# A change to a kernel

A Trainium2 kernel in raw Bass. Each change is traced through the code before it is run; then its result is given, and at the end why.

## The inputs

From the reference program:

~~~python
D_MODEL = 1024
BATCH = 1
SEQ = 512
DEPTH = 1
CHUNK = 64
EPS = 1e-6
ROPE_THETA = 10000.0
NEG_INF = -1e30
ATT_HEADS = 8
ATT_KV_HEADS = 2
ATT_HEAD_DIM = D_MODEL // ATT_HEADS
WINDOW = 128
WINDOW_CHUNKS = WINDOW // CHUNK
RET_HEADS = D_MODEL // 256
RET_QK_DIM = 256
RET_V_DIM = 512
PEER_HEADS = 8
N_KEYS = 128
N_EXPERTS = N_KEYS * N_KEYS
PEER_QUERY_DIM = 256
PEER_TOPK = 16
PEER_TOKEN_BLOCK = 128
PLE_DIM = 256
ATT_Q_W = ATT_HEADS * ATT_HEAD_DIM
ATT_KV_W = ATT_KV_HEADS * ATT_HEAD_DIM
RET_QK_W = RET_HEADS * RET_QK_DIM
RET_V_W = RET_HEADS * RET_V_DIM
IN_SPLITS = (ATT_Q_W, ATT_KV_W, ATT_KV_W, RET_QK_W, RET_QK_W, RET_V_W, RET_V_W, D_MODEL, D_MODEL)
IN_W = sum(IN_SPLITS)
kernel_name = "hybrid_swa_retention_peer_block"
_drawn_inputs = setup_inputs
def setup_inputs(seed: int = 0) -> dict:
    key = jax.random.key(seed)
    ks = jax.random.split(key, 20)
    f32 = jnp.float32
    nrm = lambda k, shape, scale: jax.random.normal(k, shape, f32) * scale
    gain = lambda k, shape: 1.0 + 0.02 * jax.random.normal(k, shape, f32)
    return {
        "x": nrm(ks[0], (BATCH, SEQ, D_MODEL), 1.0),
        "p": nrm(ks[1], (DEPTH, BATCH, SEQ, PLE_DIM), 1.0),
        "mix_norm": gain(ks[2], (DEPTH, D_MODEL)),
        "w_in": nrm(ks[3], (DEPTH, D_MODEL, IN_W), D_MODEL ** -0.5),
        "attn_sinks": nrm(ks[4], (DEPTH, ATT_HEADS), 1.0),
        "w_o_att": nrm(ks[5], (DEPTH, ATT_Q_W, D_MODEL), ATT_Q_W ** -0.5),
        "w_o_ret": nrm(ks[6], (DEPTH, RET_V_W, D_MODEL), RET_V_W ** -0.5),
        "w_out": nrm(ks[7], (DEPTH, D_MODEL, D_MODEL), D_MODEL ** -0.5),
        "ffn_norm": gain(ks[8], (DEPTH, D_MODEL)),
        "w_peer_query": nrm(ks[9], (DEPTH, D_MODEL, PEER_HEADS * PEER_QUERY_DIM), D_MODEL ** -0.5),
        "peer_sub_keys": nrm(ks[10], (DEPTH, 2, N_KEYS, PEER_QUERY_DIM // 2), (PEER_QUERY_DIM // 2) ** -0.5),
        "peer_down": nrm(ks[11], (DEPTH, N_EXPERTS, D_MODEL), D_MODEL ** -0.5),
        "peer_up": nrm(ks[12], (DEPTH, N_EXPERTS, D_MODEL), PEER_HEADS ** -0.5),
        "ple_norm": gain(ks[13], (DEPTH, D_MODEL)),
        "w_ple_gate": nrm(ks[14], (DEPTH, D_MODEL, D_MODEL), D_MODEL ** -0.5),
        "w_ple_proj": nrm(ks[15], (DEPTH, PLE_DIM, D_MODEL), PLE_DIM ** -0.5),
        "final_norm": gain(ks[16], (D_MODEL,)),
    }
def setup_inputs(seed=0):
    import zlib
    import numpy as np
    out = dict(_drawn_inputs(seed))
    spreads = {}
    factors = {'attn_sinks': 8.0, 'ple_norm': 38.508, 'final_norm': 8.173}
    for name, (base, spread) in spreads.items():
        noise = np.random.default_rng([zlib.crc32(name.encode()), seed]).standard_normal(out[name].shape)
        drawn = base * np.exp(spread * noise) if base else spread * noise
        out[name] = __import__('jax').numpy.asarray(drawn.astype(out[name].dtype))
    for name, factor in factors.items():
        out[name] = (out[name] * factor).astype(out[name].dtype)
    return out
~~~

## The kernel

This version passes the check below. Parts that the changes do not touch are left out, as marked.

~~~python
from contextlib import ExitStack
import numpy as np
import concourse.bass as bass
from concourse import mybir
F32 = mybir.dt.float32
F32R = mybir.dt.float32r
BF16 = mybir.dt.bfloat16
U32 = mybir.dt.uint32
ALU = mybir.AluOpType
ACT = mybir.ActivationFunctionType
AX_X = mybir.AxisListType.X
D, S, CHUNK, EPS = 1024, 512, 64, 1e-6
AH, AKV, ADH = 8, 2, 128
RH, RDK, RDV = 4, 256, 512
PH, NKEY, TOPK = 8, 128, 16
PLE = 256
NEG = -1e30
P = 128
KT = D // P
TT = S // P
# ... lines 21 to 28 left out
UW = 1024
RAW = 4
RING = 8
def weight_units():
    u = []
    for i in range(RH + 1):
# ... lines 35 to 38 left out
        if i < RH:
            u += [("rv", 4 * i + c) for c in range(4)] + [("rg", 4 * i + c) for c in range(4)]
    u += [("gr", m) for m in range(KT)]
    u += [("ak", 0), ("ak", 1), ("av", 0), ("av", 1)]
    u += [("aq", h) for h in range(AH)]
    for m in range(KT):
# ... lines 45 to 62 stand in the diff
        if i < RH:
            o += [("rq", 2 * i), ("rq", 2 * i + 1), ("rk", 2 * i), ("rk", 2 * i + 1)]
        if i > 0:
            o += [("wor", i - 1, m) for m in range(KT)]
        if i < RH:
            o += [("rv", i, t) for t in range(TT)] + [("rg", i, t) for t in range(TT)]
    o += [("gr", m) for m in range(KT)]
    o += [("ak", 0), ("ak", 1)] + [("av", t) for t in range(TT)]
    o += [("aq", h) for h in range(AH)]
    for m in range(KT):
# ... lines 73 to 79 stand in the diff
OUT = {k: n for n, k in enumerate(projection_outputs())}
LAST_UNIT = {}
for _k in OUT:
    if _k[0] in ("rv", "rg"):
        LAST_UNIT[_k] = UNIT[(_k[0], 4 * _k[1] + 3)]
    elif _k[0] == "wor":
# ... lines 86 to 105 stand in the diff
        def sem(name):
            return ctx.enter_context(nc.semaphore(name))
        xT = sb("xT", [P, KT, S])
        raw = sb("raw", [P, RAW, UW])
        w_hi = sb("w_hi", [P, RING, UW], F32R)
        w_lo = sb("w_lo", [P, RING, UW], F32R)
        h_hi = sb("h_hi", [P, KT, S], F32R)
        h_lo = sb("h_lo", [P, KT, S], F32R)
        b_hi = sb("b_hi", [P, KT, S], F32R)
        b_lo = sb("b_lo", [P, KT, S], F32R)
        small = sb("small", [P, SMALL])
        ident, swap, ones = small[:, 0:128], small[:, 128:256], small[:, 256:384]
        iota = small[:, 384:512]
# ... lines 119 to 123 left out
        def cut(at, n):
            assert at + n <= SCRATCH, (at, n)
            return scr[:, at:at + n]
        def cut3(at, a, b):
            return cut(at, a * b).rearrange("p (a b) -> p a b", a=a)
# ... lines 129 to 149 left out
        rope_a = cut3(11776, 2, S)
        mask = cut(12800, 1024).rearrange("p (t k) -> p t k", t=TT)
        smax, negmax, psum4, esink, rden = (misc[:, 48 + 4 * n:52 + 4 * n] for n in range(5))
        s12 = cut(5632, 2048).rearrange("p (m t k) -> p m t k", m=4, t=TT)
        taken = cut(7680, 256)
        cand = cut(7936, 256)
# ... lines 156 to 187 stand in the diff
        rope_r_landed, rope_a_landed, p_landed = sem("rope_r_landed"), sem("rope_a_landed"), sem("p_landed")
        decay_landed = [sem("decay_landed0"), sem("decay_landed1")]
        sq_ready, sq_used, ss_done = sem("sq_ready"), sem("sq_used"), sem("ss_done")
        ms_ready, rms_ready = sem("ms_ready"), sem("rms_ready")
        normed_ready, h_hi_ready, h_ready = sem("normed_ready"), sem("h_hi_ready"), sem("h_ready")
        x_ready = sem("x_ready")
        tile_ready, tile_free = sem("tile_ready"), sem("tile_free")
        rot_ready = sem("rot_ready")
        rs_done, rs_ready = sem("rs_done"), sem("rs_ready")
        rv_ready, rg_ready = sem("rv_ready"), sem("rg_ready")
        y_done, var_ready, std_ready, gn_done = sem("y_done"), sem("var_ready"), sem("std_ready"), sem("gn_done")
        tr_done, b_hi_ready, b_ready = sem("tr_done"), sem("b_hi_ready"), sem("b_ready")
        yacc_ready = sem("yacc_ready")
        swap_done, arot_done = sem("swap_done"), sem("arot_done")
        av_ready, sc_done, sc_read = sem("av_ready"), sem("sc_done"), sem("sc_read")
        max_ready, exp_ready, p_ready = sem("max_ready"), sem("exp_ready"), sem("p_ready")
        pt_done, pT_ready, pv_done = sem("pt_done"), sem("pT_ready"), sem("pv_done")
        ks_done, s12_ready, s12_free = sem("ks_done"), sem("s12_ready"), sem("s12_free")
        qp_ready = sem("qp_ready")
        top_ready, gexp_ready, sel_ready, selT_done = sem("top_ready"), sem("gexp_ready"), sem("sel_ready"), sem("selT_done")
        oh_ready, oh_used, stage_ready = sem("oh_ready"), sem("oh_used"), sem("stage_ready")
        gate_written = [sem("gate_written0"), sem("gate_written1")]
# ... lines 210 to 225 stand in the diff
        def _(sp):
            sp.dma_start(xT[:, :, :], xT_d).then_inc(x_landed, 16)
            sp.dma_start(small[:, :], small_d).then_inc(small_landed, 16)
            for s in range(RAW):
                sp.dma_start(raw[:, s, :], w_d[s]).then_inc(landed[s], 16)
            with sp.Fori(1, NU // RAW) as r:
                for s in range(RAW):
                    sp.wait_ge(lo_done, RAW * r + (s - RAW + 1))
                    sp.dma_start(raw[:, s, :], w_rounds[s][r]).then_inc(landed[s], 16)
            for u in range(NU // RAW * RAW, NU):
                sp.wait_ge(lo_done, u - RAW + 1)
# ... lines 237 to 242 left out
        def _(pool):
# ... lines 244 to 246 left out
            with pool.Fori(0, NU // RING) as r:
                for s in range(RING):
                    pool.wait_ge(hi_done, RING * r + (s + 1))
                    lower(s).then_inc(lo_done, 1)
            for u in range(NU // RING * RING, NU):
                pool.wait_ge(hi_done, u + 1)
                lower(u % RING).then_inc(lo_done, 1)
        @block.scalar
        def _(sc):
            ahead = [0]
            tiles = [0]
# ... lines 258 to 265 stand in the diff
                    upper(ahead[0], ahead[0] % RING)
                    ahead[0] += 1
            def output(key):
                whole = key[0] in ("rv", "rg", "av")
                run_ahead(LAST_UNIT[key] + (0 if whole else 4))
                wait_output(sc, key)
                return proj_bank(key)
            def to_tile(key, func):
                src = output(key)
# ... lines 275 to 278 left out
                ins = nc.scalar.activation(tile2[:, z % 2, :], src, func)
                ins.then_inc(tile_ready, 1)
                sc.wait_ge(tile_ready, z + 1)
                sc.sem_inc(free_of(key), 1)
            def norm(r, ready):
                for k in range(KT):
                    ready(k)
                    n = KT * r + k
                    if n >= 2:
                        sc.wait_ge(sq_used, n - 1)
                    nc.scalar.activation(sq[:, k % 2, :], xT[:, k, :], ACT.Square).then_inc(sq_ready, 1)
                sc.wait_ge(ms_ready, r + 1)
                nc.scalar.activation(rrms, rrms, ACT.Sqrt).then_inc(rms_ready, 1)
            def norm_upper(r):
                for k in range(KT):
                    sc.wait_ge(normed_ready, KT * r + k + 1)
                    nc.scalar.activation(h_hi[:, k, :], normed[:, k % 2, :], ACT.Copy).then_inc(h_hi_ready, 1)
# ... lines 296 to 303 left out
            for i in range(RH + 1):
# ... lines 305 to 314 left out
                if i < RH:
# ... lines 316 to 321 left out
                        sc.sem_inc(free_of(("rv", i, t)), 1)
                    for t in range(TT):
                        src = output(("rg", i, t))
                        nc.scalar.activation(r_g[:, t, :], src, ACT.Silu).then_inc(rg_ready, 1)
                        sc.wait_ge(rg_ready, TT * i + t + 1)
                        sc.sem_inc(free_of(("rg", i, t)), 1)
# ... lines 328 to 336 left out
            for t in range(TT):
                src = output(("av", t))
                nc.scalar.activation(a_v[:, t, :], src[:, 0:AKV * ADH], ACT.Copy).then_inc(av_ready, 1)
                sc.wait_ge(av_ready, t + 1)
                sc.sem_inc(free_of(("av", t)), 1)
            for i in range(AH + 4):
# ... lines 343 to 351 left out
                if 0 <= i - 3 < AH:
# ... lines 353 to 356 left out
                    nc.scalar.activation(a_pT.rearrange("p t b q -> p (t b q)"),
                                         bank[:, 5:7, :].rearrange("p a b -> p (a b)"), ACT.Copy).then_inc(pT_ready, 1)
                if 0 <= i - 4 < AH:
                    h = i - 4
                    sc.wait_ge(pv_done, h + 1)
                    nc.scalar.activation(b_hi[:, h, :], bank[:, 7, :], ACT.Copy).then_inc(b_hi_ready, 1)
            for m in range(KT):
                to_tile(("ga", m), ACT.Sigmoid)
            run_ahead(UNIT[("woa", KT - 1)] + 4)
            wait_output(sc, ("woa", KT - 1))
            for m in range(KT):
                sc.wait_ge(yacc_ready, RH * KT + m + 1)
# ... lines 369 to 375 stand in the diff
            def key_scores(m):
                sc.wait_ge(ks_done, m + 1)
                if m >= 4:
                    sc.wait_ge(s12_free, m - 3)
                nc.scalar.activation(s12[:, m % 4].rearrange("p t k -> p (t k)"), bank[:, 2 + m % 2, :],
                                     ACT.Copy).then_inc(s12_ready, 1)
            for m in range(2 * PH):
                src = output(("pq", m))
                if m >= 2:
                    sc.wait_ge(ks_done, m - 1)
                nc.scalar.activation(tile2[:, m % 2, :], src, ACT.Copy).then_inc(qp_ready, 1)
                sc.wait_ge(qp_ready, m + 1)
                sc.sem_inc(free_of(("pq", m)), 1)
# ... lines 389 to 471 stand in the diff
                    sc.wait_ge(wgt_ready, NKEY)
# ... lines 473 to 479 stand in the diff
            for m in range(KT):
                to_tile(("pg", m), ACT.Sigmoid)
            norm(3, lambda k: sc.wait_ge(x_ready, KT + k + 1))
        @block.tensor
        def _(pe):
            def mm3(out, a_hi, a_lo, c_hi, c_lo, first, last):
                nc.tensor.matmul(out, a_hi, c_hi, start=first, stop=False)
                nc.tensor.matmul(out, a_hi, c_lo, start=False, stop=False)
                return nc.tensor.matmul(out, a_lo, c_hi, start=False, stop=last)
            def bank_free(key):
# ... lines 490 to 496 stand in the diff
                s = u % RING
                for k in range(kt):
                    o = k * width + at
# ... lines 500 to 508 stand in the diff
                assert s + nu <= RING
                for t, key in enumerate(keys):
                    bank_free(key)
                    o = proj_bank(key)[:, 0:nu * P]
                    for k in range(KT):
                        ins = mm3(o, h_hi[:, k, P * t:P * t + P], h_lo[:, k, P * t:P * t + P],
# ... lines 515 to 522 stand in the diff
                    ins = nc.tensor.matmul(bank[:, 7, :], ones, sq[:, k % 2, :], start=k == 0, stop=k == KT - 1)
                    ins.then_inc(sq_used, 1)
            pe.wait_ge(small_landed, 16)
            norm(0)
            pe.wait_ge(h_ready, KT)
            for i in range(RH + 1):
# ... lines 529 to 531 left out
                if i > 0:
                    pe.wait_ge(gn_done, TT * i)
                    for c in range(4):
# ... lines 535 to 537 left out
                        for t in range(TT):
                            ins = nc.tensor.transpose(bank[:, 6 + c % 2, P * t:P * t + P],
                                                      r_g[:, t, P * c:P * c + P], ident)
                        ins.then_inc(tr_done, 1)
# ... lines 542 to 548 stand in the diff
                    if i > 0:
                        pe.wait_ge(gn_done, TT * i)
                    for j in range(TT):
                        for c in range(2):
                            ins = nc.tensor.matmul(bank[:, 2 + j, 0:S - P * j], r_k[:, c, P * j:P * j + P],
                                                   r_q[:, c, P * j:S], start=c == 0, stop=c == 1)
                        ins.then_inc(rs_done, 1)
# ... lines 556 to 558 left out
                    for t in range(TT):
                        for j in range(t + 1):
                            o = S_AT[j] + P * (t - j)
                            ins = nc.tensor.matmul(bank[:, 2 + t, :], r_s[:, o:o + P], r_v[:, j, :],
                                                   start=j == 0, stop=j == t)
                        ins.then_inc(y_done, 1)
            for m in range(KT):
                columns(("gr", m), h_hi, h_lo)
            def swap_halves(r, z):
# ... lines 568 to 570 left out
                nc.tensor.matmul(bank[:, 2, :], swap, tile2[:, z % 2, :], start=True, stop=True).then_inc(swap_done, 1)
# ... lines 572 to 577 left out
            for i in range(AH + 4):
# ... lines 579 to 582 left out
                if 0 <= i - 2 < AH:
# ... lines 584 to 588 left out
                    for t in range(TT):
# ... lines 590 to 594 left out
                        else:
                            ins = nc.tensor.matmul(o, q, a_k[:, kv, P * (t - 1):P * (t + 1)], start=True, stop=True)
                    ins.then_inc(sc_done, 1)
                if 0 <= i - 3 < AH:
# ... lines 599 to 602 left out
                    for t in range(TT):
                        for b in range(2):
                            o = ((t % 2) * 2 + b) * P
                            ins = nc.tensor.transpose(bank[:, 5 + t // 2, o:o + P],
                                                      a_s[:, h % 2, t, P * b:P * b + P], ident)
                    ins.then_inc(pt_done, 1)
                if 0 <= i - 4 < AH:
# ... lines 610 to 615 left out
                    for t in range(TT):
                        for b in range(2):
                            if t == 0 and b == 0:
                                continue
                            ins = nc.tensor.matmul(bank[:, 7, P * t:P * t + P], a_v[:, t - 1 + b, P * kv:P * kv + P],
                                                   a_pT[:, t, b, :], start=b == 0 or t == 0, stop=b == 1)
                    ins.then_inc(pv_done, 1)
# ... lines 623 to 632 left out
            def key_scores(m):
# ... lines 634 to 636 left out
                for t in range(TT):
                    ins = nc.tensor.matmul(bank[:, 2 + m % 2, P * t:P * t + P], tile2[:, m % 2, P * t:P * t + P],
                                           sub_keys[:, m % 2, :], start=True, stop=True)
                ins.then_inc(ks_done, 1)
            for m in range(2 * PH):
                columns(("pq", m), h_hi, h_lo)
# ... lines 643 to 714 stand in the diff
                columns(("pg", m), h_hi, h_lo)
            norm(3)
        @block.vector
        def _(ve):
            steps = [0]
            tiles = [0]
            def step(ins):
                steps[0] += 1
                ins.then_inc(dve_step, 1)
                ve.wait_ge(dve_step, steps[0])
            counts = {}
            def mark(ins, signal):
                counts[signal.name] = counts.get(signal.name, 0) + 1
                ins.then_inc(signal, 1)
                ve.wait_ge(signal, counts[signal.name])
            tt, ts, stt = nc.vector.tensor_tensor, nc.vector.tensor_scalar, nc.vector.scalar_tensor_tensor
# ... lines 731 to 735 left out
            def norm(r):
                norm_scale(r)
                hb = {0: 0, 1: 2 * KT, 2: 3 * KT}[r]
                for k in range(KT):
                    mark(stt(out=normed[:, k % 2, :], in0=xT[:, k, :], scalar=gains[:, r, k:k + 1], in1=rrms,
                        op0=ALU.mult, op1=ALU.mult), normed_ready)
                    ve.wait_ge(h_hi_ready, hb + k + 1)
                    mark(tt(h_lo[:, k, :], normed[:, k % 2, :], h_hi[:, k, :].bitcast(F32), ALU.subtract), h_ready)
# ... lines 744 to 884 left out
            ve.wait_ge(s12_ready, 2 * PH)
# ... lines 886 to 891 left out
            for half, dst in ((0, row_s), (1, col_s)):
# ... lines 893 to 897 left out
                for t in range(TT):
                    step(tt(pick, posf[:, t].unsqueeze(3).to_broadcast([P, PH, TOPK, TOPK]),
                            iota[:, 0:TOPK].unsqueeze(1).unsqueeze(1).to_broadcast([P, PH, TOPK, TOPK]), ALU.is_equal))
                    step(tt(pick, pick, idxf[:, t, half::2, :].unsqueeze(2).to_broadcast([P, PH, TOPK, TOPK]), ALU.mult))
                    step(nc.vector.tensor_reduce(dst[:, t].rearrange("p (h k) -> p h k", h=PH), pick, AX_X, ALU.add))
            ve.sem_inc(sel_ready, 1)
            ve.wait_ge(selT_done, 1)
            def flat(x):
# ... lines 906 to 969 stand in the diff
                ve.wait_ge(pproj_ready, m + 1)
                step(tt(prod, z, pproj[:, m, :], ALU.mult))
                ve.sem_inc(tile_free, 1)
                mark(tt(xT[:, m, :], xT[:, m, :], prod, ALU.add), x_ready)
# ... lines 974 to 1001 left out
def kernel(**inputs):
# ... lines 1003 to 1010 left out
    down = a["peer_down"][0].reshape(P, NKEY, KT, P).transpose(1, 3, 2, 0).reshape(NKEY, P, UW)
    up = a["peer_up"][0].reshape(P, NKEY, D).transpose(1, 0, 2)
    pp = a["w_ple_proj"][0].reshape(2, P, 2, 4 * P).transpose(2, 1, 0, 3).reshape(2, P, UW)
# ... lines 1014 to 1023 left out
    for n, (kind, i) in enumerate(UNITS):
# ... lines 1025 to 1042 left out
~~~

## The check

Each version is built for the chip and then run in the instruction-level simulator with its race detector on. The run must end, and the outputs must be finite and agree with the reference within bounds. A version can fail by a data race, a semaphore race, a deadlock, NaN or inf, wrong values, a read of memory that it has not written, or a refusal by the build. The simulator fills memory that was never written with NaN and refuses most reads of bytes that still belong to an earlier tile.

## Change 1, to the kernel above

~~~diff
--- before.py
+++ after.py
@@ -45,18 +45,16 @@
         u += [("ga", m), ("woa", m)]
     u += [("out", m) for m in range(KT)]
     u += [("pq", m) for m in range(2 * PH)]
-    u += [("dn", 0), ("dn", 1)]
-    for g in range(NKEY // 2):
-        if g + 1 < NKEY // 2:
-            u += [("dn", 2 * g + 2), ("dn", 2 * g + 3)]
-        u += [("up", 2 * g), ("up", 2 * g + 1)]
+    u += [("dn", e) for e in range(NKEY)]
+    u += [("up", e) for e in range(NKEY)]
     u += [("pp", 0), ("pp", 1)]
     u += [("pg", m) for m in range(KT)]
     return u
 UNITS = weight_units()
 NU = len(UNITS)
 UNIT = {k: n for n, k in enumerate(UNITS)}
-DN0 = UNIT[("dn", 0)]
+DN0, UP0 = UNIT[("dn", 0)], UNIT[("up", 0)]
+LEAD = 5
 def projection_outputs():
     o = []
     for i in range(RH + 1):
@@ -73,7 +71,6 @@
         o += [("ga", m), ("woa", m)]
     o += [("out", m) for m in range(KT)]
     o += [("pq", m) for m in range(2 * PH)]
-    o += [("z", e) for e in range(NKEY)]
     o += [("pp", m) for m in range(KT)]
     o += [("pg", m) for m in range(KT)]
     return o
@@ -86,20 +83,31 @@
         LAST_UNIT[_k] = UNIT[("wor", 4 * _k[1] + _k[2] // 2)]
     elif _k[0] == "av":
         LAST_UNIT[_k] = UNIT[("av", 1)]
-    elif _k[0] == "z":
-        LAST_UNIT[_k] = UNIT[("dn", _k[1])]
     elif _k[0] == "pp":
         LAST_UNIT[_k] = UNIT[("pp", _k[1] // 4)]
     else:
         LAST_UNIT[_k] = UNIT[_k]
+USED_AT = {}
+for _k, _n in OUT.items():
+    if _k[0] in ("rv", "rg"):
+        _units = range(LAST_UNIT[_k] - 3, LAST_UNIT[_k] + 1)
+    elif _k[0] == "av":
+        _units = range(LAST_UNIT[_k] - 1, LAST_UNIT[_k] + 1)
+    else:
+        _units = [LAST_UNIT[_k]]
+    for _u in _units:
+        USED_AT[_u] = _n
 S_AT = [0, 512, 896, 1152]
 SMALL = 808
 SCRATCH = 15104
 TG = 32
 NTG = S // TG
 JQ = 4
+STEP = 8
+FIRST_Z = 6
 def block_program(nc, xT_d, w_d, small_d, rope_r_d, decay_d, rope_a_d, mask_d, pT_d, out_d):
     gate_d = nc.dram_tensor("gate_scratch", (NTG, P, NKEY * TG), F32, kind="Internal").ap()
+    act_d = nc.dram_tensor("act_scratch", (NKEY // 2, P, 2 * S), F32, kind="Internal").ap()
     with ExitStack() as ctx:
         def sb(name, shape, dt=F32):
             return ctx.enter_context(nc.sbuf_tensor(name, shape, dt))
@@ -156,32 +164,30 @@
         val = cut(9216, 1024).rearrange("p (t m k) -> p t m k", t=TT, m=2 * PH)
         idx = cut(10240, 1024).bitcast(U32).rearrange("p (t m k) -> p t m k", t=TT, m=2 * PH)
         idxf = cut(11264, 1024).rearrange("p (t m k) -> p t m k", t=TT, m=2 * PH)
-        top = cut(12288, 512).rearrange("p (t h k) -> p t h k", t=TT, h=PH)
-        pos = cut(12800, 512).bitcast(U32).rearrange("p (t h k) -> p t h k", t=TT, h=PH)
-        posu = cut(13312, 512).bitcast(U32).rearrange("p (t h k) -> p t h k", t=TT, h=PH)
-        posf = cut(13824, 512).rearrange("p (t h k) -> p t h k", t=TT, h=PH)
+        top = cut(2048, 512).rearrange("p (t h k) -> p t h k", t=TT, h=PH)
+        pos = cut(2560, 512).bitcast(U32).rearrange("p (t h k) -> p t h k", t=TT, h=PH)
+        posu = cut(3072, 512).bitcast(U32).rearrange("p (t h k) -> p t h k", t=TT, h=PH)
+        posf = cut(3584, 512).rearrange("p (t h k) -> p t h k", t=TT, h=PH)
         pick = cut(0, 2048).rearrange("p (h k j) -> p h k j", h=PH, k=TOPK)
         row_s = cut(6144, 512).rearrange("p (t n) -> p t n", t=TT)
         col_s = cut(6656, 512).rearrange("p (t n) -> p t n", t=TT)
         gate_s = cut(7168, 512).rearrange("p (t n) -> p t n", t=TT)
         gsum = misc[:, 72:104]
         stage = cut(0, 8192).rearrange("p (b j t) -> p b j t", b=2, t=TG)
-        rowT, colT, g1, g2, g3 = (cut(8192 + 512 * n, S).rearrange("p (g c) -> p g c", g=NTG) for n in range(5))
-        gfull = cut(10752, S)
-        gpart = cut(11264, 256).bitcast(BF16)
-        onehot = cut(11776, 2048).bitcast(BF16).rearrange("p (b q n k) -> p b q n k", b=2, q=4, n=4)
-        iota_b = cut(13824, 64).bitcast(BF16)
+        rowT, colT, gateT = (cut(8192 + 512 * n, S).rearrange("p (g c) -> p g c", g=NTG) for n in range(3))
+        onehot = cut(9728, 2048).rearrange("p (b q n k) -> p b q n k", b=2, q=4, n=2)
+        act = cut3(13056, 4, S)
         gates = cut(0, 4096).rearrange("p (b g j t) -> p b g j t", b=2, g=NTG, j=JQ)
-        act = cut3(4096, 2, S)
-        wgt = cut3(5120, 2, S)
-        pT = cut3(14080, 2, S)
+        acts = cut(4096, 4096).rearrange("p (b j t) -> p b j t", b=2, j=JQ)
+        wgt = cut3(8192, 2, S)
+        pT = cut3(11776, 2, S)
         pproj = cut3(0, KT, S)
         final = cut3(0, KT, S)
         bank = ctx.enter_context(nc.psum_tensor("bank", [P, 8, 512], F32))
         landed = [sem(f"landed{i}") for i in range(RAW)]
         hi_done = sem("hi_done")
         lo_done = sem("lo_done")
-        unit_used = sem("unit_used")
+        z_done = sem("z_done")
         proj_done = sem("proj_done")
         proj_free = [sem("proj_free0"), sem("proj_free1")]
         x_landed, small_landed = sem("x_landed"), sem("small_landed")
@@ -210,16 +216,29 @@
         gate_landed = [sem("gate_landed0"), sem("gate_landed1")]
         act_ready, wgt_ready, wgt_hi_ready, wgt_split = sem("act_ready"), sem("wgt_ready"), sem("wgt_hi_ready"), sem("wgt_split")
         up_done, up_added = sem("up_done"), sem("up_added")
+        act_written = [sem("act_written0"), sem("act_written1")]
+        acts_landed = [sem("acts_landed0"), sem("acts_landed1")]
         p_hi_ready, p_split, pproj_ready = sem("p_hi_ready"), sem("p_split"), sem("pproj_ready")
         final_ready, stored = sem("final_ready"), sem("stored")
         dve_step = sem("dve_step")
         block = ctx.enter_context(nc.Block())
         w_rounds = w_d[0:NU // RAW * RAW].rearrange("(r s) p n -> s r p n", s=RAW)
-        gate_quads = gate_d.rearrange("g p n -> p g n")
+        gate_quads = gate_d.rearrange("g p (i b n) -> b i p g n", b=2, n=JQ * TG)
+        act_quads = act_d.rearrange("(i b a) p n -> b i p a n", b=2, a=2)
+        gate_pairs = gate_d.rearrange("(i b) p n -> b i p n", b=2)
+        act_pairs = act_d.rearrange("(i a) p n -> a i p n", a=STEP // 2)
         def proj_bank(key):
             return bank[:, OUT[key] % 2, :]
         def wait_output(eng, key):
             eng.wait_ge(proj_done, OUT[key] + 1)
+        def wait_used(eng, u):
+            kind, e = UNITS[u]
+            if kind == "dn":
+                eng.wait_ge(z_done, e + 1)
+            elif kind == "up":
+                eng.wait_ge(up_done, e + 1)
+            else:
+                eng.wait_ge(proj_done, USED_AT[u] + 1)
         def free_of(key):
             return proj_free[OUT[key] % 2]
         @block.sync
@@ -258,8 +277,8 @@
             def upper(u, u_mod):
                 s = u_mod % RAW
                 sc.wait_ge(landed[s], 4 * (u - s) + 16)
-                if not isinstance(u, int) or u >= RING:
-                    sc.wait_ge(unit_used, u - (RING - 1))
+                if isinstance(u, int) and u >= RING:
+                    wait_used(sc, u - RING)
                 nc.scalar.activation(w_hi[:, u_mod, :], raw[:, s, :], ACT.Copy).then_inc(hi_done, 1)
             def run_ahead(u):
                 while ahead[0] <= min(u, NU - 1):
@@ -369,7 +388,6 @@
                 nc.scalar.activation(h_hi[:, m, :], yacc[:, m, :], ACT.Copy).then_inc(h_hi_ready, 1)
             run_ahead(UNIT[("out", KT - 1)])
             norm(1, lambda k: sc.wait_ge(x_ready, k + 1))
-            norm_upper_base = 2
             for k in range(KT):
                 sc.wait_ge(normed_ready, KT + k + 1)
                 nc.scalar.activation(h_hi[:, k, :], normed[:, k % 2, :], ACT.Copy).then_inc(h_hi_ready, 1)
@@ -389,83 +407,96 @@
                 if m > 0:
                     key_scores(m - 1)
             key_scores(2 * PH - 1)
+            run_ahead(DN0 + LEAD - 1)
+            def gelu(i, c):
+                e = STEP * i + c
+                u = DN0 + LEAD + e
+                if isinstance(i, int) and i == 0:
+                    upper(u, u % RING)
+                else:
+                    sc.wait_ge(z_done, e - (RING - LEAD - 1))
+                    upper(u, (DN0 + LEAD + c) % RING)
+                sc.wait_ge(z_done, e + 1)
+                if c % 2 == 0 and not (isinstance(i, int) and STEP * i + c < 4):
+                    sc.wait_ge(act_written[c // 2 % 2], 32 * i + 16 * (c // 4))
+                nc.scalar.activation(act[:, c % 4, :], bank[:, c % 2, :], ACT.Gelu_apprx_tanh).then_inc(act_ready, 1)
+                if c % 2 == 1:
+                    sc.wait_ge(act_ready, e + 1)
+                    sc.dma_start(act_pairs[c // 2][i], act[:, c % 4 - 1:c % 4 + 1, :].rearrange("p a t -> p (a t)")).then_inc(
+                        act_written[c // 2 % 2], 16)
+            def move_gates(j, q):
+                b = q // (TG // 4)
+                if q % (TG // 4) == 0 and not isinstance(j, int):
+                    sc.wait_ge(gate_written[b], 16 * j)
+                sc.wait_ge(oh_used, 16 * j + (q + 1))
+                t = 4 * (q % (TG // 4))
+                nc.scalar.activation(stage[:, b, :, t:t + 4].rearrange("p j t -> p t j"),
+                                     bank[:, 2 + q % 4, :].rearrange("p (t j) -> p t j", t=4),
+                                     ACT.Copy).then_inc(stage_ready, 1)
+                if q % (TG // 4) == TG // 4 - 1:
+                    sc.wait_ge(stage_ready, 16 * j + (q + 1))
+                    sc.dma_start(gate_pairs[b][j], stage[:, b].rearrange("p j t -> p (j t)")).then_inc(gate_written[b], 16)
+            def gelu_turn(i):
+                for c in range(STEP):
+                    gelu(i, c)
+            def read_back(i, b):
+                sc.dma_start(gates[:, b].rearrange("p g j t -> p g (j t)"), gate_quads[b][i]).then_inc(gate_landed[b], 16)
+                for par in range(2):
+                    sc.wait_ge(act_written[par], 32 * i + 16 * (b + 1))
+                sc.dma_start(acts[:, b].rearrange("p (a j) t -> p a (j t)", a=2), act_quads[b][i]).then_inc(acts_landed[b], 16)
+            def gate_turn(j):
+                for c in range(STEP):
+                    gelu(j + (FIRST_Z + 1), c)
+                    move_gates(j, 2 * c)
+                    move_gates(j, 2 * c + 1)
+            gelu_turn(0)
+            gelu_turn(1)
             sc.wait_ge(top_ready, 1)
             nc.scalar.activation(gate_s.rearrange("p t n -> p (t n)"), gate_s.rearrange("p t n -> p (t n)"),
                                  ACT.Exp).then_inc(gexp_ready, 1)
-            run_ahead(DN0 + 5)
-            def move_gates(it):
-                for b in range(2):
-                    sc.wait_ge(gate_written[b], 16 * it)
-                    for q in range(TG // 4):
-                        n = 16 * it + (8 * b + q)
-                        sc.wait_ge(oh_used, n + 1)
-                        nc.scalar.activation(stage[:, b, :, 4 * q:4 * q + 4].rearrange("p j t -> p t j"),
-                                             bank[:, 2 + q % 4, :].rearrange("p (t j) -> p t j", t=4),
-                                             ACT.Copy).then_inc(stage_ready, 1)
-                    sc.wait_ge(stage_ready, 16 * it + (8 * b + 8))
-                    sc.dma_start(gate_pairs[b][it], stage[:, b].rearrange("p j t -> p (j t)")).then_inc(gate_written[b], 16)
-            gate_pairs = gate_d.rearrange("(i b) p n -> b i p n", b=2)
-            with sc.Fori(0, NTG // 2) as it:
-                move_gates(it)
-            for b in range(2):
-                sc.wait_ge(gate_written[b], 16 * (NTG // 2))
-            def read_gates(quad, b):
-                nc.scalar.dma_start(gates[:, b].rearrange("p g j t -> p g (j t)"), quad).then_inc(gate_landed[b], 16)
-            def gate_src(q):
-                return gate_quads[:, :, q * JQ * TG:(q + 1) * JQ * TG]
-            quads2 = gate_d.rearrange("g p (i b n) -> b i p g n", b=2, n=JQ * TG)
-            def gelu(e, e8):
-                sc.wait_ge(proj_done, e + (OUT[("z", 0)] + 1))
-                if not isinstance(e, int) or e >= 2:
-                    sc.wait_ge(wgt_ready, e - 1)
-                nc.scalar.activation(act[:, e8 % 2, :], bank[:, (OUT[("z", 0)] + e8) % 2, :],
-                                     ACT.Gelu_apprx_tanh).then_inc(act_ready, 1)
-            def gelu_free(e, e8):
-                sc.wait_ge(act_ready, e + 1)
-                sc.sem_inc(proj_free[(OUT[("z", 0)] + e8) % 2], 1)
-            def weight_upper(e, e8):
-                sc.wait_ge(wgt_ready, e + 1)
-                if not isinstance(e, int) or e >= 4:
-                    sc.wait_ge(up_done, 4 * (e - e8 % 2) - 8)
-                nc.scalar.activation(b_hi[:, e8 % 4, :], wgt[:, e8 % 2, :], ACT.Copy).then_inc(wgt_hi_ready, 1)
-            nc.scalar.dma_start(gates[:, 0].rearrange("p g j t -> p g (j t)"), quads2[0][0]).then_inc(gate_landed[0], 16)
-            nc.scalar.dma_start(pT[:, :, :], pT_d).then_inc(p_landed, 16)
-            for e in range(2):
-                gelu(e, e)
-                gelu_free(e, e)
-                weight_upper(e, e)
+            with sc.Fori(2, FIRST_Z + 1) as i:
+                gelu_turn(i)
+            gate_turn(0)
+            sc.dma_start(pT[:, :, :], pT_d).then_inc(p_landed, 16)
+            with sc.Fori(1, NTG // 2) as j:
+                gate_turn(j)
             sc.wait_ge(p_landed, 16)
             for k in range(2):
                 nc.scalar.activation(b_hi[:, 4 + k, :], pT[:, k, :], ACT.Copy).then_inc(p_hi_ready, 1)
-            assert ahead[0] == DN0 + 6
-            def expert_step(it, last=False):
-                for gg in range(4):
-                    final_group = last and gg == 3
-                    for c in range(2):
-                        e8 = 2 * gg + 2 + c
-                        e = 8 * it + e8
-                        if final_group:
-                            continue
-                        few = last and gg == 2
-                        for n in ((c,) if few else (2 * c, 2 * c + 1)):
-                            n += DN0 + 4 * gg + 6
-                            upper(16 * it + n, n % RING)
-                        gelu(e, e8)
-                        gelu_free(e, e8)
-                        if c == 0 and e8 % 4 == 2 and not (last and e8 == 6):
-                            b = (e8 // 4 + 1) % 2
-                            nxt = 2 * it + (e8 // 4 + 1)
-                            if not (isinstance(it, int) and it == 0 and e8 == 2):
-                                sc.wait_ge(wgt_ready, 8 * it + (e8 - 2))
-                            src = quads2[b][it] if e8 == 2 else quads2[b][it + 1]
-                            nc.scalar.dma_start(gates[:, b].rearrange("p g j t -> p g (j t)"),
-                                                src).then_inc(gate_landed[b], 16)
-                        weight_upper(e, e8)
-            expert_step(0)
-            with sc.Fori(1, NKEY // 8 - 1) as it:
-                expert_step(it)
-            expert_step(NKEY // 8 - 1, last=True)
-            ahead[0] = UNIT[("up", NKEY - 1)] + 1
+            for c in range(STEP):
+                gelu(NKEY // STEP - 1, c)
+                if c == 2:
+                    for b in range(2):
+                        sc.wait_ge(gate_written[b], 16 * (NTG // 2))
+                    read_back(0, 0)
+                    read_back(0, 1)
+            AHEAD = 2
+            def weight_upper(e, c):
+                sc.wait_ge(wgt_ready, e + 1)
+                if not isinstance(e, int) or e >= 4:
+                    sc.wait_ge(up_done, e - 3)
+                nc.scalar.activation(b_hi[:, c % 4, :], wgt[:, c % 2, :], ACT.Copy).then_inc(wgt_hi_ready, 1)
+            def up_turn(i):
+                last = isinstance(i, int) and i > 0
+                for c in range(STEP):
+                    e = STEP * i + c
+                    if isinstance(i, int):
+                        upper(UP0 + LEAD + e, (UP0 + LEAD + e) % RING)
+                    else:
+                        sc.wait_ge(up_done, e - (RING - LEAD - 1))
+                        upper(UP0 + LEAD + e, (UP0 + LEAD + c) % RING)
+                    if not last or c + AHEAD < STEP:
+                        weight_upper(e + AHEAD, (c + AHEAD) % STEP)
+                    if not last and c % JQ == JQ - 1:
+                        sc.wait_ge(wgt_ready, e + 1)
+                        read_back(i + 1, c // JQ)
+            for e in range(AHEAD):
+                weight_upper(e, e)
+            up_turn(0)
+            with sc.Fori(1, NKEY // STEP - 1) as i:
+                up_turn(i)
+            up_turn(NKEY // STEP - 1)
+            ahead[0] = UP0 + NKEY + LEAD
             for m in range(KT):
                 src = output(("pp", m))
                 if m == 0:
@@ -473,7 +504,7 @@
                 nc.scalar.activation(pproj[:, m, :], src, ACT.Copy).then_inc(pproj_ready, 1)
                 sc.wait_ge(pproj_ready, m + 1)
                 sc.sem_inc(free_of(("pp", m)), 1)
-            norm(2, lambda k: sc.wait_ge(up_added, KT * (NKEY // 2 - 1) + k + 1))
+            norm(2, lambda k: sc.wait_ge(up_added, k + 1))
             for k in range(KT):
                 sc.wait_ge(normed_ready, 2 * KT + k + 1)
                 nc.scalar.activation(h_hi[:, k, :], normed[:, k % 2, :], ACT.Copy).then_inc(h_hi_ready, 1)
@@ -490,7 +521,7 @@
                 n = OUT[key]
                 if n >= 2:
                     pe.wait_ge(proj_free[n % 2], n // 2)
-            def columns(key, r_hi, r_lo, kt=KT, u=None, at=0, width=P, last_use=True):
+            def columns(key, r_hi, r_lo, kt=KT, u=None, at=0, width=P):
                 u = UNIT[key] if u is None else u
                 pe.wait_ge(lo_done, u + 1)
                 bank_free(key)
@@ -500,9 +531,6 @@
                     ins = mm3(proj_bank(key), w_hi[:, s, o:o + P], w_lo[:, s, o:o + P],
                               r_hi[:, k, :], r_lo[:, k, :], k == 0, k == kt - 1)
                 ins.then_inc(proj_done, 1)
-                if last_use:
-                    pe.wait_ge(proj_done, OUT[key] + 1)
-                    pe.sem_inc(unit_used, 1)
             def tokens(keys, kind, u0, nu):
                 pe.wait_ge(lo_done, u0 + nu)
                 s = u0 % RING
@@ -515,8 +543,6 @@
                                   w_hi[:, s:s + nu, k * P:k * P + P], w_lo[:, s:s + nu, k * P:k * P + P],
                                   k == 0, k == KT - 1)
                     ins.then_inc(proj_done, 1)
-                pe.wait_ge(proj_done, OUT[keys[-1]] + 1)
-                pe.sem_inc(unit_used, nu)
             def norm(r):
                 for k in range(KT):
                     pe.wait_ge(sq_ready, KT * r + k + 1)
@@ -542,7 +568,7 @@
                     pe.wait_ge(b_ready, 4 * i)
                     for m in range(KT):
                         columns(("wor", i - 1, m), b_hi, b_lo, kt=4, u=UNIT[("wor", 4 * (i - 1) + m // 2)],
-                                at=P * (m % 2), width=2 * P, last_use=m % 2 == 1)
+                                at=P * (m % 2), width=2 * P)
                 if i < RH:
                     tokens([("rv", i, t) for t in range(TT)], "rv", UNIT[("rv", 4 * i)], 4)
                     pe.wait_ge(rot_ready, 2 * i + 2)
@@ -643,72 +669,73 @@
                 if m > 0:
                     key_scores(m - 1)
             key_scores(2 * PH - 1)
+            def down(i, c):
+                e = STEP * i + c
+                pe.wait_ge(lo_done, e + (DN0 + 1))
+                if isinstance(i, int) and i == 0 and c < 2:
+                    pe.wait_ge(proj_free[c], (OUT[("pp", 0)] + 1 - c) // 2)
+                else:
+                    pe.wait_ge(act_ready, e - 1)
+                s = (DN0 + c) % RING
+                for k in range(KT):
+                    ins = mm3(bank[:, c % 2, :], w_hi[:, s, P * k:P * k + P], w_lo[:, s, P * k:P * k + P],
+                              h_hi[:, k, :], h_lo[:, k, :], k == 0, k == KT - 1)
+                ins.then_inc(z_done, 1)
+            def down_turn(i):
+                for c in range(STEP):
+                    down(i, c)
+            def scatter(j, q):
+                pe.wait_ge(oh_ready, 16 * j + (q + 1))
+                if not (isinstance(j, int) and q < 4):
+                    pe.wait_ge(stage_ready, 16 * j + (q - 3))
+                for x in range(4):
+                    ins = nc.tensor.matmul(bank[:, 2 + q % 4, P * x:P * x + P], onehot[:, q % 2, x, 0, :],
+                                           onehot[:, q % 2, x, 1, :], start=True, stop=True)
+                ins.then_inc(oh_used, 1)
+            def scatter_turn(j):
+                for c in range(STEP):
+                    down(j + (FIRST_Z + 1), c)
+                    scatter(j, 2 * c)
+                    scatter(j, 2 * c + 1)
+            down_turn(0)
+            with pe.Fori(1, FIRST_Z) as i:
+                down_turn(i)
             pe.wait_ge(s12_ready, 2 * PH)
             pe.wait_ge(sel_ready, 1)
             for n, src in enumerate((row_s, col_s, gate_s)):
                 for t in range(TT):
                     ins = nc.tensor.transpose(bank[:, 4 + n, P * t:P * t + P], src[:, t, :], ident)
             ins.then_inc(selT_done, 1)
-            def scatter(it, peeled=False):
-                for b in range(2):
-                    for q in range(TG // 4):
-                        n = 16 * it + (8 * b + q)
-                        pe.wait_ge(oh_ready, n + 1)
-                        if not (peeled and 8 * b + q < 4):
-                            pe.wait_ge(stage_ready, n - 3)
-                        for x in range(4):
-                            for part in range(3):
-                                ins = nc.tensor.matmul(bank[:, 2 + q % 4, P * x:P * x + P], onehot[:, q % 2, x, 0, :],
-                                                       onehot[:, q % 2, x, 1 + part, :], start=part == 0, stop=part == 2)
-                        ins.then_inc(oh_used, 1)
-            scatter(0, peeled=True)
-            with pe.Fori(1, NTG // 2) as it:
-                scatter(it)
+            down_turn(FIRST_Z)
+            scatter_turn(0)
+            with pe.Fori(1, NTG // 2) as j:
+                scatter_turn(j)
+            down_turn(NKEY // STEP - 1)
+            pe.wait_ge(act_ready, NKEY)
             pe.wait_ge(stage_ready, S // 4)
-            def down_step(it, e8):
-                u_c = DN0 + (e8 if e8 < 2 else 2 + 4 * ((e8 - 2) // 2) + e8 % 2)
-                pe.wait_ge(lo_done, 16 * it + (u_c + 1))
-                n_c = OUT[("z", 0)] + e8
-                pe.wait_ge(proj_free[n_c % 2], 4 * it + n_c // 2)
-                s = u_c % RING
-                for k in range(KT):
-                    ins = mm3(bank[:, n_c % 2, :], w_hi[:, s, P * k:P * k + P], w_lo[:, s, P * k:P * k + P],
-                              h_hi[:, k, :], h_lo[:, k, :], k == 0, k == KT - 1)
-                ins.then_inc(proj_done, 1)
-                pe.wait_ge(proj_done, 8 * it + (n_c + 1))
-                pe.sem_inc(unit_used, 1)
-            def up_step(it, gg, last_group=False):
-                u_c = DN0 + 4 * gg + (2 if last_group else 4)
-                pe.wait_ge(lo_done, 16 * it + (u_c + 2))
-                pe.wait_ge(wgt_split, 8 * it + (2 * gg + 2))
+            def up(i, c):
+                e = STEP * i + c
+                pe.wait_ge(lo_done, e + (UP0 + 1))
+                pe.wait_ge(wgt_split, e + 1)
+                first = isinstance(i, int) and i == 0 and c == 0
+                last = isinstance(i, int) and i > 0 and c == STEP - 1
+                s = (UP0 + c) % RING
                 for m in range(KT):
-                    if not (isinstance(it, int) and 32 * it + KT * gg + m < 4):
-                        pe.wait_ge(up_added, 32 * it + (KT * gg + m - 3))
-                    for c in range(2):
-                        s = (u_c + c) % RING
-                        w = (2 * gg + c) % 4
-                        ins = mm3(bank[:, 2 + m % 4, :], w_hi[:, s, P * m:P * m + P], w_lo[:, s, P * m:P * m + P],
-                                  b_hi[:, w, :], b_lo[:, w, :], c == 0, c == 1)
-                    ins.then_inc(up_done, 1)
-                pe.wait_ge(up_done, 32 * it + KT * (gg + 1))
-                pe.sem_inc(unit_used, 2)
-            def expert_step(it, last=False):
-                for gg in range(4):
-                    last_group = last and gg == 3
-                    if not last_group:
-                        down_step(it, 2 * gg + 2)
-                        down_step(it, 2 * gg + 3)
-                    up_step(it, gg, last_group)
-            down_step(0, 0)
-            down_step(0, 1)
-            expert_step(0)
-            with pe.Fori(1, NKEY // 8 - 1) as it:
-                expert_step(it)
-            expert_step(NKEY // 8 - 1, last=True)
+                    ins = mm3(bank[:, m, :], w_hi[:, s, P * m:P * m + P], w_lo[:, s, P * m:P * m + P],
+                              b_hi[:, c % 4, :], b_lo[:, c % 4, :], first, last)
+                ins.then_inc(up_done, 1)
+            def up_turn(i):
+                for c in range(STEP):
+                    up(i, c)
+            up_turn(0)
+            with pe.Fori(1, NKEY // STEP - 1) as i:
+                up_turn(i)
+            up_turn(NKEY // STEP - 1)
+            pe.wait_ge(up_added, 2)
             pe.wait_ge(p_split, 2)
             for m in range(KT):
                 columns(("pp", m), b_hi[:, 4:6], b_lo[:, 4:6], kt=2, u=UNIT[("pp", m // 4)], at=P * (m % 4),
-                        width=4 * P, last_use=m % 4 == 3)
+                        width=4 * P)
             norm(2)
             pe.wait_ge(h_ready, 4 * KT)
             for m in range(KT):
@@ -906,64 +933,46 @@
                 return x.rearrange("p g c -> p (g c)")
             step(nc.vector.tensor_copy(flat(rowT), bank[:, 4, :]))
             step(nc.vector.tensor_copy(flat(colT), bank[:, 5, :]))
-            step(nc.vector.tensor_copy(gfull, bank[:, 6, :]))
-            step(nc.vector.tensor_copy(iota_b, iota))
-            for part in (g1, g2, g3):
-                step(nc.vector.tensor_copy(gpart, gfull))
-                step(nc.vector.tensor_copy(flat(part), gpart))
-                step(tt(gfull, gfull, flat(part), ALU.subtract))
-            def one_hots(it, peeled=False):
-                for b in range(2):
-                    for q in range(TG // 4):
-                        n = 16 * it + (8 * b + q)
-                        if not (peeled and 8 * b + q < 2):
-                            ve.wait_ge(oh_used, n - 1)
-                        for x in range(4):
-                            c = 4 * q + x
-                            row, col = rowT2[:, b, it, c:c + 1], colT2[:, b, it, c:c + 1]
-                            ts(onehot[:, q % 2, x, 0, :], iota_b, row, None, ALU.is_equal)
-                            for k, part in enumerate(parts2):
-                                ins = ts(onehot[:, q % 2, x, 1 + k, :], iota_b, col, part[:, b, it, c:c + 1],
-                                         ALU.is_equal, ALU.mult)
-                        ins.then_inc(oh_ready, 1)
-            def by_pair(x):
-                return x.rearrange("p (i b) c -> p b i c", b=2)
-            rowT2, colT2, parts2 = by_pair(rowT), by_pair(colT), [by_pair(g) for g in (g1, g2, g3)]
-            one_hots(0, peeled=True)
-            with ve.Fori(1, NTG // 2) as it:
-                one_hots(it)
-            def weigh(it, e8, q_par, q_count):
-                ve.wait_ge(act_ready, 8 * it + (e8 + 1))
-                ve.wait_ge(gate_landed[q_par], 16 * it + 16 * q_count)
-                tt(wgt[:, e8 % 2, :].rearrange("p (g t) -> p g t", g=NTG),
-                   act[:, e8 % 2, :].rearrange("p (g t) -> p g t", g=NTG),
-                   gates[:, q_par, :, e8 % 4, :], ALU.mult).then_inc(wgt_ready, 1)
-                ve.wait_ge(wgt_hi_ready, 8 * it + (e8 + 1))
-                tt(b_lo[:, e8 % 4, :], wgt[:, e8 % 2, :], b_hi[:, e8 % 4, :].bitcast(F32),
-                   ALU.subtract).then_inc(wgt_split, 1)
-            def add_up(it, gg):
-                for m in range(KT):
-                    ve.wait_ge(up_done, 32 * it + (KT * gg + m + 1))
-                    if not isinstance(it, int) or it > 0 or gg > 0:
-                        ve.wait_ge(up_added, 32 * it + (KT * gg + m - 7))
-                    tt(xT[:, m, :], bank[:, 2 + m % 4, :], xT[:, m, :], ALU.add).then_inc(up_added, 1)
-            for e in range(2):
-                weigh(0, e, 0, 1)
+            step(nc.vector.tensor_copy(flat(gateT), bank[:, 6, :]))
+            by_pair = [x.rearrange("p (i b) c -> p b i c", b=2) for x in (rowT, colT, gateT)]
+            def one_hots(j):
+                for q in range(2 * TG // 4):
+                    if not (isinstance(j, int) and q < 2):
+                        ve.wait_ge(oh_used, 16 * j + (q - 1))
+                    for x in range(4):
+                        c = 4 * (q % (TG // 4)) + x
+                        row, col, gate = (v[:, q // (TG // 4), j, c:c + 1] for v in by_pair)
+                        ts(onehot[:, q % 2, x, 0, :], iota, row, None, ALU.is_equal)
+                        ins = ts(onehot[:, q % 2, x, 1, :], iota, col, gate, ALU.is_equal, ALU.mult)
+                    ins.then_inc(oh_ready, 1)
+            one_hots(0)
+            with ve.Fori(1, NTG // 2) as j:
+                one_hots(j)
             for k in range(2):
                 ve.wait_ge(p_hi_ready, k + 1)
                 mark(tt(b_lo[:, 4 + k, :], pT[:, k, :], b_hi[:, 4 + k, :].bitcast(F32), ALU.subtract), p_split)
-            def expert_step(it, last=False):
-                for gg in range(4):
-                    if not (last and gg == 3):
-                        for c in range(2):
-                            e8 = 2 * gg + 2 + c
-                            weigh(it, e8, (e8 // 4) % 2, e8 // 8 + 1)
-                    add_up(it, gg)
-            expert_step(0)
-            with ve.Fori(1, NKEY // 8 - 1) as it:
-                expert_step(it)
-            expert_step(NKEY // 8 - 1, last=True)
-            ve.wait_ge(up_added, KT * NKEY // 2)
+            def weigh(i, c):
+                b = c // JQ
+                if c % JQ == 0:
+                    ve.wait_ge(gate_landed[b], 16 * i + 16)
+                    ve.wait_ge(acts_landed[b], 16 * i + 16)
+                tt(wgt[:, c % 2, :].rearrange("p (g t) -> p g t", g=NTG),
+                   acts[:, b, c % JQ, :].rearrange("p (g t) -> p g t", g=NTG),
+                   gates[:, b, :, c % JQ, :], ALU.mult).then_inc(wgt_ready, 1)
+                ve.wait_ge(wgt_hi_ready, STEP * i + (c + 1))
+                tt(b_lo[:, c % 4, :], wgt[:, c % 2, :], b_hi[:, c % 4, :].bitcast(F32),
+                   ALU.subtract).then_inc(wgt_split, 1)
+            def weigh_turn(i):
+                for c in range(STEP):
+                    if not (isinstance(i, int) and c < 2):
+                        ve.wait_ge(wgt_split, STEP * i + (c - 1))
+                    weigh(i, c)
+            weigh_turn(0)
+            with ve.Fori(1, NKEY // STEP) as i:
+                weigh_turn(i)
+            ve.wait_ge(up_done, NKEY)
+            for m in range(KT):
+                mark(tt(xT[:, m, :], bank[:, m, :], xT[:, m, :], ALU.add), up_added)
             norm(2)
             for m in range(KT):
                 z = next_tile()
~~~

### Trace

1. Diff in order.
- Unit list: all "dn", then all "up". `UP0`, `LEAD = 5` are new, and the "z" outputs go.
- `USED_AT`, `STEP = 8`, `FIRST_Z = 6`, DRAM `act_d` are new.
- Scratch: `top/pos/posu/posf` at 2048..4096, `gateT` at 9216, fp32 `onehot` 9728..11776, `act` 13056..15104, `acts` 4096..8192, `wgt` 8192, `pT` 11776.
- Semaphores: `unit_used` out; `z_done`, `act_written`, `acts_landed` in. `wait_used` replaces the count.
- Scalar: `gelu`, `move_gates`, `read_back`, `weight_upper`, `up_turn`. `norm(2, ...)` now waits `up_added >= k + 1`.
- Tensor: `down` on banks 0,1; `scatter` on banks 2..5; `up` accumulates over all experts in banks 0..7; then `pe.wait_ge(up_added, 2)`.
- Vector: one gate part, `weigh` from `acts`, and eight final adds.

2. Ring reuse: is a slot rewritten early? For z, unit DN0+5+e displaces DN0+e-3, which needs `z_done >= e-2`. The wait is `e - (RING - LEAD - 1)` = e-2. Turn 0 uses `wait_used`: e=3 displaces dn 0 and waits 1. For up, UP0+5+e displaces UP0+e-3 and the wait is `up_done >= e-2`. At e=127 the unit is UP0+132, and `ahead[0] = UP0 + 133` agrees. Earlier units wait `proj_done` at their last output, and `USED_AT` lists all the units that each `tokens` call reads.

3. Banks 0,1 for z. The first two downs wait `(OUT[("pp", 0)] + 1 - c) // 2`, the number of earlier outputs in bank c. Later ones wait `act_ready >= e-1`, meaning gelu e-2 has read that bank. Gelu waits `z_done >= e+1`. Ordered both ways.

4. `act` slots and semaphores. Pair 4i+c/2 has parity c//2%2. At i=1, c=0, slots 0,1 were last stored by e=4,5, the second store of parity 0; the wait is 32. At c=4 it is 48. One store per parity is in flight, so the Trainium skill's DMA warning about two in-flight DMAs sharing a count does not apply. `act_pairs[c // 2][i]` is row 4i+c//2, and `act_quads[b][i]` is rows 4i+2b, 4i+2b+1, which are what `read_back` needs: its wait is 32i+16(b+1) on both parities.

5. Scatter. `scatter` q waits `stage_ready >= 16j+q-3`, freeing bank 2+q%4. `move_gates` waits `oh_used >= 16j+q+1`. `one_hots` waits `oh_used >= 16j+q-1` for its two slots. `stage` half b waits `gate_written[b] >= 16j` for j≥1. Fp32 one-hot times gate has one nonzero term per (key, selected) pair, and the products sum over the selections on the partition axis. `onehot` size is 2·4·2·128 = 2048, which fits 9728..11776. The selT banks 4..6 are copied by the vector engine before `oh_ready` 1, so scatter in bank 4 follows.

6. Scratch overlap. `act` ends at 15104 = SCRATCH. During the early gelu turns the vector engine selects with `top..posf` at 2048..4096, `pick` 0..2048, `s12` 5632.., `idxf` up to 12288: none reach 13056. `stage` over these is written only after `oh_used`, past the transposes. `pT` at 11776 overlaps `idxf` and the old `onehot` tail; the new `onehot` ends at 11776 and `idxf` is finished by the first `oh_used`. The names on left-out lines cannot be checked.

7. Deadlock between turns? The vector engine's `sel_ready` needs Exp, which follows gelu turns 0,1 (z 0..15). Tensor issues turns 0..5 before waiting on `sel_ready`, stalling at e=18 on `act_ready >= 17` until Exp is done. Turn 6 follows the transposes on tensor, and scalar's turn 6 needs only z. Progress holds.

8. Up phase. `read_back(0, b)` comes after both `gate_written` reach 128, so `stage` is no longer being read. `weight_upper(e)` waits `up_done >= e-3` for its slot of four, and `b_lo` follows through `wgt_hi_ready`. `weigh` at c=0 of turn i+1 is wanted by scalar at c=6 of turn i, and its read was issued at c=3; half 1 is issued at c=7 and wanted at c=2 of the next turn. No cycle appears. Before the first `up`, `act_ready >= 128` and `stage_ready >= 128` free banks 0..5; bank 6 is covered by step 5, and bank 7 was read by the vector engine in the earlier norm. Each bank holds one accumulation group: start at e=0, stop at e=127.

9. The drain. Vector waits `up_done >= 128`, then for m=0..7 reads `bank[:, m, :]` and increments `up_added`. Tensor waits `up_added >= 2`, which covers banks 0 and 1 where the "pp" outputs go. `pproj` over `gates` waits `wgt_ready >= NKEY`.

10. Next on tensor is `norm(2)`: `nc.tensor.matmul(bank[:, 7, :], ones, sq[:, k % 2, :], start=k == 0, ...)`. Bank 7 now holds the accumulated up result for m=7; formerly up used only banks 2..5. Is the k=0 write held behind the vector read of bank 7, i.e. `up_added` 8? The wait is `sq_ready >= 2*KT + 1`. Scalar's first Square waits `ready(0)`, which is `up_added >= 1`. The `sq_used` wait for n=16 is 15, long met.

11. Other edges that might close it: the pp columns wait `lo_done` (pool and scalar), `proj_free` (scalar after `pproj`), and `p_split` (vector, before `weigh`). Scalar's pp part waits `proj_done` and `wgt_ready`, both earlier than the adds; `run_ahead` there waits `up_done`. Scalar's wait for `up_added >= 8` sits at k=7, after the Square that releases the k=0 matmul. `ms_ready` follows the matmuls. So only adds 0 and 1 are ordered before the k=0 write, and the read at m=7 is not.

12. Consequence. Eight pp outputs, each of six matmuls with a scalar drain, will probably outlast the remaining six adds, so values may come out right; the ordering is nonetheless absent. The Trainium skill's PSUM page says a TensorE write and a VectorE read in one bank and quadrant must be semaphore-guarded, since hardware does not arbitrate. Matmuls at k=1..6 are likewise under-ordered. For k=7 the wait is 8.

13. Weighing: ring, act, gate, weight and deadlock checks close on printed lines. The one open pair is the tensor write to bank 7 in `norm(2)` against the vector's final add from bank 7. The forecast is a data race on PSUM bank 7; the remaining doubt is whether the pp delay hides it from the detector.

Verdict before the run: it fails with a data race (chance of passing: 20 in 100).

### Result

The version failed with a data race.

~~~text
PsumBankConflict: PSUM bank conflict (core 0): PE WRITE(bank) and the earlier DVE READ(bank) both use PSUM bank 7, partitions 0-31, and nothing orders them: the earlier instruction is DVE instruction #2216 and engine PE is only synchronized with DVE instructions through #2210.
Prior Instruction I-12450 : DVE TensorTensor wait:S[up_added]>=7 out=[dt.float32@xT_set+3584:[[4096, 128], [1, 512]]] in=[dt.float32@bank_set+3584:[[4096, 128], [1, 512]], dt.float32@xT_set+3584:[[4096, 128], [1, 512]]] op=AluOpType.add  update:S[up_added]++1
Current Instruction I-8385 :  PE Matmult wait:S[sq_ready]>=17 out=[dt.float32@bank_set+3584:[[4096, 128], [1, 512]]] in=[dt.float32@scr_set+8704:[[15104, 128], [1, 512]], dt.float32@small_set+256:[[808, 128], [1, 128]]] start_tensor_calc=True stop_tensor_calc=False tile_size=(128, 128) tile_position=(0, 0)  update:S[sq_used]++1
~~~

## Trying a fix

Steps 10 and 11 found this. DVE #2216 is the m=7 add reading bank 7; PE knows only through #2210, the m=1 add, from `pe.wait_ge(up_added, 2)`. The refused matmul waits `sq_ready>=17`, which is `2*KT + 1`. PE needs all KT adds.

~~~diff
--- before.py
+++ after.py
@@ -732,5 +732,5 @@
                 up_turn(i)
             up_turn(NKEY // STEP - 1)
-            pe.wait_ge(up_added, 2)
+            pe.wait_ge(up_added, KT)
             pe.wait_ge(p_split, 2)
             for m in range(KT):
~~~

The wait for KT adds puts every vector read of banks 0 to 7 before both the pp columns and the bank 7 matmuls of `norm(2)`. It adds no cycle: the adds need only `up_done >= NKEY`, already issued, and `up_added` reaches exactly 8. The remaining risk is a second race or wrong value in the tail, where `sq`, `normed` and other names rest on left-out lines. The message came late in the program, so most phases had already run. Chance of passing: 86 in 100.

The patched version passed the check.

The run confirms that waiting for KT adds suffices, and the check found no second fault; no chip run was made. The fault is cured, with more order than needed: "pp" columns use only banks 0 and 1, yet now wait for all eight adds. The wait for KT directly before `norm(2)`, keeping the 2 here, would keep that overlap. "the adds need only `up_done >= NKEY`" omits `mark`: each later add waits for its predecessor.

## Why change 1 failed

The deciding rule is in the Trainium skill's PSUM page: a TensorE write and a VectorE read of one bank and quadrant need ordering, because hardware does not arbitrate. The unchanged norm matmul was safe before because up results used only banks 2 to 5. On a chip an overlap would raise an error or spoil data, but the intervening pp work may keep the two apart in time; no version was run on one.

The trace in hindsight. Steps 10 and 11 decided it: bank 7's new user, then only adds 0 and 1 ordered before the k=0 write.

Two side remarks are wrong in detail. Step 6 says `pT` overlaps "the old `onehot` tail"; the old `onehot` was `cut(11776, 2048)`, so `pT` at 11776 meets its start, and that buffer is gone here. The conclusion stands, as the new one ends at 11776. Step 11 calls the `proj_done` of the pp outputs earlier than the adds; the tensor engine signals it only after `pe.wait_ge(up_added, 2)`, so it follows adds 0 and 1. It still carries nothing about adds 2 to 7, so that conclusion stands too.

Step 12's "will probably outlast" was a guess about time; the result shows that the checker objects to the missing order regardless. Step 6 rests partly on left-out scratch names. The ring, act, gate and deadlock steps fit the pass of the patched version, which changes one wait count.

To carry over. When an accumulation spreads to more PSUM banks, list every later TensorE writer of each newly used bank and check that a wait, its own or one earlier in the chain, orders it after the last read of that bank, not just after the reads of the banks reused first.
